# A change to a kernel

A Trainium2 kernel in Tile for eight cores. Each change is traced through the code before it is run; then its result is given, and at the end why.

## The inputs

From the reference program:

~~~python
D_MODEL = 1024
BATCH = 1
SEQ = 1024
DEPTH = 1
SSD_D_INNER = 1024
SSD_HEAD_DIM = 64
SSD_HEADS = SSD_D_INNER // SSD_HEAD_DIM
SSD_GROUPS = 2
SSD_D_STATE = 128
SSD_CONV = 4
SSD_CHUNK = 128
SSD_CONV_DIM = SSD_D_INNER + 2 * SSD_GROUPS * SSD_D_STATE
SSD_NORM_EPS = 1e-5
DA_HEADS = 8
DA_HEAD_DIM = 64
DA_WIDTH = DA_HEADS * 2 * DA_HEAD_DIM
ROPE_THETA = 500000.0
ROPE_DIM = DA_HEAD_DIM // 4
Q_BLOCK = 128
SUBLN_EPS = 1e-5
D_FF = 2816
FFN_CONV = 3
N_BRANCH = 2
NORM_EPS = 1e-6
IN_SPLITS = (
    SSD_D_INNER,
    SSD_D_INNER + SSD_CONV_DIM,
    SSD_D_INNER + SSD_CONV_DIM + SSD_HEADS,
    SSD_D_INNER + SSD_CONV_DIM + SSD_HEADS + DA_WIDTH,
    SSD_D_INNER + SSD_CONV_DIM + SSD_HEADS + 2 * DA_WIDTH,
    SSD_D_INNER + SSD_CONV_DIM + SSD_HEADS + 3 * DA_WIDTH,
)
IN_WIDTH = SSD_D_INNER + SSD_CONV_DIM + SSD_HEADS + 3 * DA_WIDTH + N_BRANCH * D_MODEL
kernel_name = 'hybrid_ssd_diffattn_gated_convffn'
~~~

The reference program's inputs, by name, type and shape, before any split over the cores:

~~~text
x: bfloat16 [1, 1024, 1024]
c: bfloat16 [1, 1024]
w_ada: bfloat16 [1, 1024, 6144]
b_ada: bfloat16 [1, 6144]
pre_norm1_w: bfloat16 [1, 1024]
w_in: bfloat16 [1, 1024, 7696]
conv_ssd_w: bfloat16 [1, 4, 1536]
conv_ssd_b: bfloat16 [1, 1536]
dt_bias: bfloat16 [1, 16]
a_log: bfloat16 [1, 16]
d_skip: bfloat16 [1, 16]
ssd_norm_w: bfloat16 [1, 1024]
w_ssd_o: bfloat16 [1, 1024, 1024]
lambda_q1: bfloat16 [1, 64]
lambda_k1: bfloat16 [1, 64]
lambda_q2: bfloat16 [1, 64]
lambda_k2: bfloat16 [1, 64]
subln_w: bfloat16 [1, 128]
w_attn_o: bfloat16 [1, 1024, 1024]
w_out: bfloat16 [1, 1024, 1024]
post_norm1_w: bfloat16 [1, 1024]
pre_norm2_w: bfloat16 [1, 1024]
w_up: bfloat16 [1, 1024, 5632]
conv_ffn_w: bfloat16 [1, 3, 5632]
conv_ffn_b: bfloat16 [1, 5632]
w_down: bfloat16 [1, 2816, 1024]
post_norm2_w: bfloat16 [1, 1024]
~~~

## The kernel

This version passes the check below. Parts that the changes do not touch are left out, as marked.

~~~python
import numpy as np
import ml_dtypes
import concourse.bass as bass
import concourse.tile as tile
from concourse import mybir
AF = mybir.ActivationFunctionType
ALU = mybir.AluOpType
BF = mybir.dt.bfloat16
F32 = mybir.dt.float32
AX = mybir.AxisListType.X
ALL = [list(range(8))]
NEG = -1.0e30
def input_shard_spec():
    return {}
def _const_bf():
    p = np.arange(128)
    ident = np.eye(128)
    u = (p[:, None] <= p[None, :]).astype(np.float32)
    sl = (p[:, None] > p[None, :]).astype(np.float32)
    mq = np.where(p[None, :] > p[:, None], NEG, 0.0)
    mk = np.where(p[:, None] > p[None, :], NEG, 0.0)
    ones = np.ones((128, 128))
    return np.concatenate([ident, u, sl, mq, mk, ones], axis=1).astype(ml_dtypes.bfloat16)
def _const_q():
    p = np.zeros((128, 128))
    for s in range(2):
        for j in range(8):
            p[64 * s + 8 + j, 64 * s + j] = -1.0
            p[64 * s + j, 64 * s + 8 + j] = 1.0
    pos = np.arange(1024, dtype=np.float32)
    inv = np.power(np.float32(500000.0), -np.arange(0, 16, 2, dtype=np.float32) / np.float32(16.0)).astype(np.float32)
    ang = (inv[:, None] * pos[None, :]).astype(np.float32)
    co, si = np.ones((128, 1024)), np.zeros((128, 1024))
    for s in range(2):
        for j in range(2):
            co[64 * s + 8 * j:64 * s + 8 * j + 8] = np.cos(ang)
            si[64 * s + 8 * j:64 * s + 8 * j + 8] = np.sin(ang)
    return np.concatenate([p, co, si], axis=1).astype(ml_dtypes.bfloat16)
def kernel(tc, ins, outs):
    nc = tc.nc
    V, S, G, T, Y = nc.vector, nc.scalar, nc.gpsimd, nc.tensor, nc.sync
    out = outs[0]
    pid = nc.partition_id()
    def dep(inst, on):
        tc.add_manual_dep(
            inst.ins, on.ins.name,
            mybir.DependencyInfo(mybir.DependencyClass.Sync, mybir.DependencyReason.DATA),
            reason="stream")
    chain = []
    def stream(out_ap, in_ap, depth=3):
        i = Y.dma_start(out=out_ap, in_=in_ap)
        if len(chain) >= depth:
            dep(i, chain[-depth])
        chain.append(i)
        return i
    with tc.sbuf_pool(name="c", bufs=1) as cp, tc.sbuf_pool(name="w", bufs=1) as wp, \
            tc.sbuf_pool(name="t", bufs=2) as tp, tc.psum_pool(name="ps", bufs=3) as pp:
        def ps(shape, dt=F32, name="ps"):
            return pp.tile(shape, dt, tag="ps", name=name, bufs=3)
        def ps2(name="S"):
            return pp.tile([128, 1024], F32, tag="S", name=name, bufs=2)
        TAGS = {"qb": ("pT", 4), "qr": ("pT", 4), "b512": ("pT", 4), "jk5": ("jk", 2)}
        def tt(shape, dt, name, bufs=2):
            tag, bufs = TAGS.get(name, (name, bufs))
            return tp.tile(shape, dt, tag=tag, name=name, bufs=bufs)
        R2 = 54 * 1024
        PR = R2
        P2 = PR + 32 * 1024
        HR = P2 + 40 * 1024
        def at(shape, dt, name, off):
            return wp.tile(shape, dt, name=name, offset=off)
        ada1 = at([128, 8, 256], BF, "ada1", 0)
        xt = [at([128, 1024], BF, f"xt{i}", 4096 + 2048 * i) for i in range(8)]
        wbc = at([128, 8, 512], BF, "wbc", 20480)
        wqkv = at([128, 8, 386], BF, "wqkv", 28672)
# ... lines 76 to 78 left out
        ada2 = at([128, 8, 512], BF, "ada2", 46 * 1024)
        wso = at([128, 8, 1024], BF, "wso", PR)
        wao = at([128, 8, 1024], BF, "wao", PR + 16384)
        wout = at([128, 8, 1024], BF, "wout", 36 * 1024)
# ... lines 83 to 88 left out
        dgx = [at([128, 128], BF, f"dg{i}", 45184 + 256 * i) for i in range(7)] + [cp.tile([128, 128], BF, name="dg7")]
# ... lines 90 to 106 left out
        cq = at([128, 2048], BF, "cq", B0 + 4096)
# ... lines 108 to 112 left out
        hT = at([128, 8, 1027], BF, "hT", HR)
        x1 = at([128, 1024], F32, "x1", HR)
        yn = at([128, 8, 128], BF, "yn", HR + 4096)
        ms_ = at([128, 8, 128], BF, "ms_", HR + 6144)
        mT = at([128, 8, 128], BF, "mT", HR + 8192)
        x1b = at([128, 1024], BF, "x1b", HR + 10240)
        hT2 = at([128, 8, 130], BF, "hT2", HR + 12288)
        x2 = at([128, 1024], BF, "x2", HR + 14368)
        w_ada = ins["w_ada"][0]
        w_in = ins["w_in"][0]
        w_up = ins["w_up"][0]
        xd_ = ins["x"][0]
        def kp(ap):
            return ap.rearrange("(k p) n -> p k n", p=128)
        def r128(v):
            return v.rearrange("(k p) -> k p", p=128)
        crow = cp.tile([8, 128], BF, name="crow")
        S.dma_start(out=crow[:], in_=r128(ins["c"][0]))
        cb = cp.tile([128, 768], BF, name="cb")
        S.dma_start(out=cb[:], in_=nc.inline_tensor(_const_bf(), name="cbf")[:, :])
        IDN, U, SL, MQ, MK, ONE = [cb[:, 128 * i:128 * i + 128] for i in range(6)]
        t1 = cp.tile([106, 128], BF, name="t1")
        S.dma_start(out=t1[8:16, :], in_=r128(ins["pre_norm1_w"][0]))
        S.dma_start(out=t1[24:72, :], in_=r128(ins["b_ada"][0]))
        stream(ada1[:], kp(w_ada[:, bass.ds(pid * 256, 256)]))
        for i in range(8):
            stream(xt[i][:], xd_[128 * i:128 * i + 128, :], 4)
        def rows(dst, src):
            Y.dma_start(out=dst, in_=src)
        rows(t1[0:8, :], r128(ins["c"][0]))
        rows(t1[16:24, :], r128(ins["pre_norm2_w"][0]))
        rows(t1[72:76, :], r128(ins["conv_ssd_b"][0, 1024:1536]))
        for j in range(4):
            rows(t1[76 + 4 * j:80 + 4 * j, :], r128(ins["conv_ssd_w"][0, j, 1024:1536]))
        rows(t1[92:93, :], ins["conv_ssd_b"][:, bass.ds(pid * 128, 128)])
        rows(t1[93:97, :], ins["conv_ssd_w"][0, :, bass.ds(pid * 128, 128)])
        rows(t1[97:105, :], r128(ins["ssd_norm_w"][0]))
        rows(t1[105:106, :], ins["subln_w"][:, :])
        for j, o in enumerate((2576, 3600, 4624)):
            stream(wqkv[:, :, 128 * j:128 * j + 128], kp(w_in[:, bass.ds(pid * 128 + o, 128)]))
        stream(wqkv[:, :, 384:386], kp(w_in[:, bass.ds(pid * 2 + 2560, 2)]))
        pq_ = cp.tile([128, 128], BF, name="pq_")
        cqd = nc.inline_tensor(_const_q(), name="cqd")
        Y.dma_start(out=pq_[:], in_=cqd[:, 0:128])
        Y.dma_start(out=cq[:], in_=cqd[:, 128:2176])
        lamv = cp.tile([128, 4, 64], BF, name="lamv")
        for j, n in enumerate(("lambda_q1", "lambda_k1", "lambda_q2", "lambda_k2")):
            Y.dma_start(out=lamv[:, j, :], in_=ins[n][0, :].partition_broadcast(128))
        dtv = cp.tile([128, 2, 2], BF, name="dtv")
        Y.dma_start(out=dtv[:, 0, :], in_=ins["dt_bias"][0, bass.ds(pid * 2, 2)].partition_broadcast(128))
        Y.dma_start(out=dtv[:, 1, :], in_=ins["a_log"][0, bass.ds(pid * 2, 2)].partition_broadcast(128))
        stream(wbc[:], kp(w_in[:, 2048:2560]))
        stream(wxs[:], kp(w_in[:, bass.ds(pid * 128 + 1024, 128)]))
        dsk = cp.tile([128, 1], BF, name="dsk")
        for h in range(2):
            Y.dma_start(out=dsk[64 * h:64 * h + 64, :], in_=ins["d_skip"][0, bass.ds(pid * 2 + h, 1)].partition_broadcast(64))
        stream(wz[:], kp(w_in[:, bass.ds(pid * 128, 128)]))
        for j, o in enumerate((5648, 6672)):
            stream(wg[:, :, 128 * j:128 * j + 128], kp(w_in[:, bass.ds(pid * 128 + o, 128)]))
        pn_w = cp.tile([16, 128], BF, name="pn_w")
        rows(pn_w[0:8, :], r128(ins["post_norm1_w"][0]))
        rows(pn_w[8:16, :], r128(ins["post_norm2_w"][0]))
        t2 = cp.tile([88, 128], BF, name="t2")
        t3 = cp.tile([88, 128], BF, name="t3")
        for j in range(2):
            rows(t2[44 * j:44 * j + 44, :], r128(ins["conv_ffn_w"][0, j]))
        rows(t3[0:44, :], r128(ins["conv_ffn_w"][0, 2]))
        rows(t3[44:88, :], r128(ins["conv_ffn_b"][0]))
        stream(ada2[:], kp(w_ada[:, bass.ds(pid * 512 + 2048, 512)]))
        xo = cp.tile([128, 1024], BF, name="xo")
        stream(xo[:], xd_[bass.ds(pid * 128, 128), :])
        def ld(w, n, depth=2):
            for q in range(4):
                stream(w[:, 2 * q:2 * q + 2, :], kp(ins[n][0][256 * q:256 * q + 256, :]), depth)
        def ld_up(i, depth=2):
            o = 256 * (i // 2) + 2816 * (i % 2)
            stream(wup[i][:], kp(w_up[:, o:o + 256]), depth)
        def ld_dn(i):
            stream(wdn[i][:], kp(ins["w_down"][0][256 * i:256 * i + 256, :]))
        ld(wso, "w_ssd_o")
        ld(wao, "w_attn_o")
        nhalf = cp.tile([128, 8], F32, name="nhalf")
        V.memset(nhalf[:], -0.5)
        def rsqrt(dst, src, scale, eps, name):
            n = src.shape[-1]
            tmp = tt([128, n], F32, "rs" + name)
            V.tensor_scalar(tmp[:], src, scale, eps, ALU.mult, ALU.add)
            G.tensor_tensor(dst, tmp[:], nhalf[:, 0:n], ALU.pow)
        pc = ps([128, 8], BF)
        T.transpose(pc[:], crow[:], IDN[0:8, 0:8])
        ct = cp.tile([128, 8], F32, name="ct")
        V.tensor_copy(ct[:], pc[:])
        cth = cp.tile([128, 8], F32, name="cth")
        S.activation(cth[:], ct[:], AF.Tanh, scale=0.5)
        cs0 = cp.tile([128, 8], F32, name="cs0")
        V.scalar_tensor_tensor(cs0[:], cth[:], 1.0, ct[:], ALU.add, ALU.mult)
        csl = cp.tile([128, 8], BF, name="csl")
        V.tensor_scalar(csl[:], cs0[:], 0.5, None, ALU.mult)
        def modvec(wt, nb, name):
            pm = ps([128, nb])
            for j in range(nb):
                for k in range(8):
                    T.matmul(pm[:, j:j + 1], lhsT=wt[:, k, 128 * j:128 * j + 128], rhs=csl[:, k:k + 1], start=k == 0, stop=k == 7)
            ms = cp.tile([128, nb], F32, name="ms" + name)
            V.tensor_copy(ms[:], pm[:])
            mg = cp.tile([128, 8, nb], F32, name="mg" + name)
            with tc.collective(replica_groups=ALL, shared_outs=[mg[:]], sems=1) as cc:
                inc = cc.remote_dma_broadcast_einops(mg[:], ms[:], remote_sem=cc.sems[0], repeat="R p f -> S p R f")
                cc.wait_inc(cc.sems[0], inc, acquire=[mg[:]])
            return mg[:].rearrange("p r j -> p (r j)")
        m1 = modvec(ada1, 2, "1")
        pt0 = ps([128, 72], BF)
        T.transpose(pt0[:], t1[0:72, :], IDN[0:72, 0:72])
        PT0 = cp.tile([128, 72], F32, name="PT0")
        V.tensor_copy(PT0[:], pt0[:])
        sh1 = cp.tile([128, 8], F32, name="sh1")
        A1 = cp.tile([128, 8], F32, name="A1")
        ssx = cp.tile([128, 8], F32, name="ssx")
        rsx = cp.tile([128, 8], F32, name="rsx")
        V.memset(hT[:, :, 0:3], 0.0)
        for g in range(2):
            for i in range(4 * g, 4 * g + 4):
                jk = tt([128, 1024], BF, "jk")
                if i % 2 == 0:
                    S.activation(jk[:], xt[i][:], AF.Square, accum_out=ssx[:, i:i + 1])
                else:
                    V.scalar_tensor_tensor(jk[:], xt[i][:], 1.0, xt[i][:], ALU.mult, ALU.mult, accum_out=ssx[:, i:i + 1])
                if i % 2 == 1:
                    rsqrt(rsx[:, i - 1:i + 1], ssx[:, i - 1:i + 1], 1.0 / 1024, 1e-6, "x")
                    for j in (i - 1, i):
                        V.tensor_scalar(dgx[j][:], IDN, rsx[:, j:j + 1], None, ALU.mult)
            if g == 0:
                V.tensor_tensor(sh1[:], m1[:, 0:8], PT0[:, 24:32], ALU.add)
                V.tensor_tensor(A1[:], m1[:, 8:16], PT0[:, 32:40], ALU.add)
                V.scalar_tensor_tensor(A1[:], A1[:], 1.0, PT0[:, 8:16], ALU.add, ALU.mult)
            for k in range(8):
                if k % 4 == 0:
                    big = ps2()
                px = big[:, 512 * (k % 2):512 * (k % 2) + 512] if k % 4 < 2 else ps([128, 512])
                for i in range(4):
                    T.matmul(px[:, 128 * i:128 * i + 128], lhsT=xt[4 * g + i][:, 128 * k:128 * k + 128], rhs=dgx[4 * g + i][:], start=True, stop=True)
                dst = hT[:, k, 3 + 512 * g:3 + 512 * g + 512]
                if k % 2 == 0:
                    S.activation(dst, px[:, 0:512], AF.Identity, bias=sh1[:, k:k + 1], scale=A1[:, k:k + 1])
                else:
                    V.tensor_scalar(dst, px[:, 0:512], A1[:, k:k + 1], sh1[:, k:k + 1], ALU.mult, ALU.add)
        pt = ps([128, 106], BF)
        T.transpose(pt[:], t1[:], IDN[0:106, 0:106])
        PT1 = cp.tile([128, 106], F32, name="PT1")
        V.tensor_copy(PT1[:], pt[:])
        hw = cp.tile([128, 25], F32, name="hw")
        V.tensor_scalar(hw[:], PT1[:, 72:97], 0.5, None, ALU.mult)
        def qk_half(j, g):
            dst = (qT, kT)[j]
            sl_ = slice(512 * g, 512 * g + 512)
            p_ = ps([128, 512])
            for k in range(8):
                T.matmul(p_[:], lhsT=wqkv[:, k, 128 * j:128 * j + 128], rhs=hT[:, k, 3 + 512 * g:515 + 512 * g], start=k == 0, stop=k == 7)
            qb = tt([128, 512], BF, "qb")
            S.activation(qb[:], p_[:], AF.Copy, scale=0.125 if j == 0 else 1.0)
            p2_ = ps([128, 512])
            T.matmul(p2_[:], lhsT=pq_[:], rhs=qb[:], start=True, stop=True)
            qr = tt([128, 512], BF, "qr")
            V.tensor_tensor(qr[:], p2_[:], cq[:, 1024 + 512 * g:1536 + 512 * g], ALU.mult)
            V.tensor_tensor(dst[:, sl_], qb[:], cq[:, sl_], ALU.mult)
            V.tensor_tensor(dst[:, sl_], dst[:, sl_], qr[:], ALU.add)
        dtr = cp.tile([128, 8, 2], F32, name="dtr")
        def v_tiles(i0, n):
            p_ = ps([128, 3, 130])
            for i in range(n):
                for k in range(8):
                    t0 = 3 + 128 * (i0 + i)
                    T.matmul(p_[:, i, :], lhsT=hT[:, k, t0:t0 + 128], rhs=wqkv[:, k, 256:386], start=k == 0, stop=k == 7)
            S.copy(va[:, i0:i0 + n, :], p_[:, 0:n, 0:128])
            V.tensor_copy(dtr[:, i0:i0 + n, :], p_[:, 0:n, 128:130])
        V.memset(xr[:, 0:3], 0.0)
        def xs_half(g):
            px = ps([128, 512])
            for k in range(8):
                T.matmul(px[:], lhsT=wxs[:, k, :], rhs=hT[:, k, 3 + 512 * g:515 + 512 * g], start=k == 0, stop=k == 7)
            S.copy(xr[:, 3 + 512 * g:515 + 512 * g], px[:])
            S.activation(xc[:, 512 * g:512 * g + 512], px[:], AF.Identity, bias=hw[:, 20:21], scale=hw[:, 24:25])
        def a2a(dst, src):
            with tc.collective(replica_groups=ALL, shared_outs=[dst], sems=1) as cc:
                inc = cc.remote_dma_broadcast_einops(dst, src, remote_sem=cc.sems[0], rearrange="R p S f -> S p R f")
                cc.wait_inc(cc.sems[0], inc, acquire=[dst])
        qk_half(0, 0)
        qk_half(1, 0)
        v_tiles(0, 3)
        qk_half(0, 1)
        qk_half(1, 1)
        V.tensor_copy(hTo[:], hT[:, :, bass.ds(pid * 128, 131)])
        for b2 in range(2):
            pb = ps([128, 2, 131])
# ... lines 307 to 315 left out
        bct = cp.tile([128, 4, 128], BF, name="bct")
        S.activation(bct[:], bcx[:], AF.Tanh)
        bcs = cp.tile([128, 4, 128], BF, name="bcs")
# ... lines 319 to 328 left out
        v_tiles(3, 3)
        v_tiles(6, 2)
        xs_half(1)
        for i in range(9):
            ld_up(i)
        lj = cp.tile([128, 64], F32, name="lj")
        ls = cp.tile([128, 2], F32, name="ls")
        for j in range(2):
            V.scalar_tensor_tensor(lj[:], lamv[:, 2 * j, :], 1.0, lamv[:, 2 * j + 1, :], ALU.mult, ALU.mult, accum_out=ls[:, j:j + 1])
        le = cp.tile([128, 2], F32, name="le")
        S.activation(le[:], ls[:], AF.Exp)
        lamc = cp.tile([128, 2], F32, name="lamc")
        V.memset(lamc[:, 0:1], 1.0)
        V.scalar_tensor_tensor(lamc[:, 1:2], le[:, 1:2], -0.2, le[:, 0:1], ALU.add, ALU.subtract)
        av = cp.tile([128, 2], F32, name="av")
        S.activation(av[:], dtv[:, 1, :], AF.Exp)
        sub8 = cp.tile([128, 1], F32, name="sub8")
        V.tensor_scalar(sub8[:], PT1[:, 105:106], 0.8, None, ALU.mult)
        asend = cp.tile([128, 8, 128], BF, name="asend")
        att = {}
# ... lines 349 to 370 left out
        def sC(i):
            pr, dg = att[i]
            if i % 4 == 3:
                att["o"] = pp.tile([128, 4, 128], F32, tag="o", name="po", bufs=1)
# ... lines 375 to 400 left out
        def sD(i):
            pt2 = ps([128, 128], BF)
            T.transpose(pt2[:], att[i][:], IDN)
            V.tensor_scalar(asend[:, i, :], pt2[:], sub8[:], None, ALU.mult)
        dt = cp.tile([128, 8, 2], F32, name="dt")
        la = cp.tile([128, 8, 2], F32, name="la")
        de = cp.tile([128, 2, 8, 2], F32, name="de")
        pv = [cp.tile([128, 128], F32, name=f"pv{j}") for j in range(2)]
        dD = cp.tile([128, 128], BF, name="dD")
        dskf = cp.tile([128, 1], F32, name="dskf")
        yrecv = cp.tile([128, 8, 128], BF, name="yrecv")
        grecv = cp.tile([128, 8, 2, 128], BF, name="grecv")
        GB = cp.tile([128, 2, 1024], BF, name="GB")
        CF = cp.tile([128, 4, 44], F32, name="CF")
        A2 = cp.tile([128, 8], F32, name="A2")
        mod2 = cp.tile([128, 32], F32, name="mod2")
        sh2 = mod2[:, 8:16]
        def f_dt():
# ... lines 419 to 422 left out
            lab = cp.tile([128, 8, 2], BF, name="lab")
# ... lines 424 to 430 left out
        def f_conv():
            for tap in range(3):
                V.scalar_tensor_tensor(xc[:], xr[:, tap:tap + 1024], hw[:, 21 + tap:22 + tap], xc[:], ALU.mult, ALU.add)
            S.activation(xth[:], xc[:], AF.Tanh)
            V.scalar_tensor_tensor(xsT[:], xth[:], 1.0, xc[:], ALU.add, ALU.mult)
            V.tensor_copy(dskf[:], dsk[:])
            V.tensor_scalar(dD[:], IDN, dskf[:], None, ALU.mult)
        def f_z(g):
            pz = ps([128, 512])
            for k in range(8):
                T.matmul(pz[:], lhsT=wz[:, k, :], rhs=hT[:, k, 3 + 512 * g:515 + 512 * g], start=k == 0, stop=k == 7)
            zt = tt([128, 512], F32, "f512", 3)
            S.activation(zt[:], pz[:], AF.Tanh, scale=0.5)
            V.scalar_tensor_tensor(sz[:, 512 * g:512 * g + 512], zt[:], 1.0, pz[:], ALU.add, ALU.mult)
        def f_ea():
            V.tensor_copy(lax[:], att["lab"][:].unsqueeze(3).to_broadcast([128, 8, 2, 64]))
            for g in range(2):
                pe = ps([128, 512])
                for c in range(4):
                    T.matmul(pe[:, 128 * c:128 * c + 128], lhsT=lax[:, 4 * g + c].rearrange("p h d -> p (h d)"), rhs=U, start=True, stop=True)
                S.activation(eaT[:, 512 * g:512 * g + 512], pe[:], AF.Exp)
        def f_dec(h):
            for g in range(2):
                pe = ps([128, 4, 128])
                for c in range(4):
                    am = tt([128, 128], BF, "am", 4)
                    G.tensor_scalar(am[:], SL, la[:, 4 * g + c, h:h + 1], None, ALU.mult)
                    T.matmul(pe[:, c, :], lhsT=am[:], rhs=U, start=True, stop=True)
                S.activation(dec[:, h, 4 * g:4 * g + 4, :], pe[:], AF.Exp)
        def f_xt():
            pxt = ps([128, 8, 128], BF)
            for c in range(8):
                T.transpose(pxt[:, c, :], xsT[:, 128 * c:128 * c + 128], IDN)
            V.tensor_tensor(xdt[:], pxt[:].rearrange("p c (h d) -> p (c h) d", h=2), dt[:].rearrange("p c h -> p (c h)").unsqueeze(2).to_broadcast([128, 16, 64]), ALU.mult)
            V.tensor_tensor(xde[:], xdt[:], de[:, 0].rearrange("p c h -> p (c h)").unsqueeze(2).to_broadcast([128, 16, 64]), ALU.mult)
        def f_cb():
            for g in range(2):
                pcb = ps([128, 4, 128])
                for c in range(4):
                    T.matmul(pcb[:, c, :], lhsT=brecv[:, 4 * g + c, 0, :], rhs=brecv[:, 4 * g + c, 1, :], start=True, stop=True)
                V.tensor_tensor(cbm[:, 4 * g:4 * g + 4, :], pcb[:], U.unsqueeze(1).to_broadcast([128, 4, 128]), ALU.mult)
        def f_wt():
            for h in range(2):
                V.tensor_tensor(dec[:, h], cbm[:], dec[:, h], ALU.mult)
        def f_state():
            V.memset(pvb[:, 0, :], 0.0)
            for g in range(2):
# ... lines 478 to 483 left out
                for c in range(4):
# ... lines 485 to 493 left out
                    G.tensor_copy(pvb[:, cc_ + 1, :], new[:])
        def f_y(g):
            p1 = ps([128, 512])
            p2 = ps([128, 512])
            T.matmul(p1[:], lhsT=dD[:], rhs=xsT[:, 512 * g:512 * g + 512], start=True, stop=False)
            for c in range(4):
                cc_ = 4 * g + c
                for h in range(2):
                    T.matmul(p1[64 * h:64 * h + 64, 128 * c:128 * c + 128], lhsT=xdt[:, 2 * cc_ + h, :], rhs=dec[:, h, cc_, :], start=False, stop=c == 3)
                T.matmul(p2[:, 128 * c:128 * c + 128], lhsT=pvb[:, cc_, :], rhs=brecv[:, cc_, 1, :], start=True, stop=True)
            ya = tt([128, 512], F32, "f512", 3)
            V.tensor_tensor(ya[:], p2[:], eaT[:, 512 * g:512 * g + 512], ALU.mult)
            V.tensor_tensor(ya[:], ya[:], p1[:], ALU.add)
            V.scalar_tensor_tensor(ysend[:, 4 * g:4 * g + 4, :].rearrange("p a b -> p (a b)"), ya[:], 0.5, sz[:, 512 * g:512 * g + 512], ALU.mult, ALU.mult)
            if g == 1:
                a2a(yrecv[:], ysend[:])
        def f_gate(a, g):
            pg = ps([128, 512])
            for k in range(8):
                T.matmul(pg[:], lhsT=wg[:, k, 128 * a:128 * a + 128], rhs=hT[:, k, 3 + 512 * g:515 + 512 * g], start=k == 0, stop=k == 7)
            S.activation(gsend[:, 4 * g:4 * g + 4, a, :], pg[:].rearrange("p (r t) -> p r t", r=4), AF.Tanh, scale=0.5)
            if a == 1 and g == 1:
                a2a(grecv[:].rearrange("p r a t -> p r (a t)"), gsend[:].rearrange("p r a t -> p r (a t)"))
                V.tensor_scalar(grecv[:], grecv[:], 0.5, 0.5, ALU.mult, ALU.add)
        def f_mod2():
            att["m2"] = modvec(ada2, 4, "2")
            ld(wout, "w_out")
        def f_gb():
            m2 = att["m2"]
            V.tensor_tensor(mod2[:], m2, PT1[:, 40:72], ALU.add)
            V.scalar_tensor_tensor(A2[:], mod2[:, 16:24], 1.0, PT1[:, 16:24], ALU.add, ALU.mult)
            ppn = ps([128, 16], BF)
            T.transpose(ppn[:], pn_w[:], IDN[0:16, 0:16])
            g12 = cp.tile([128, 16], BF, name="g12")
            V.tensor_tensor(g12[:, 0:8], mod2[:, 0:8], ppn[:, 0:8], ALU.mult)
            V.tensor_tensor(g12[:, 8:16], mod2[:, 24:32], ppn[:, 8:16], ALU.mult)
            pgr = ps([16, 128], BF)
            T.transpose(pgr[:], g12[:], IDN)
            gr = cp.tile([16, 128], BF, name="gr")
            V.tensor_copy(gr[:], pgr[:])
            for a in range(2):
                for hf in range(2):
                    pgb = ps([128, 512])
                    for c in range(4):
                        j = 8 * a + 4 * hf + c
                        T.matmul(pgb[:, 128 * c:128 * c + 128], lhsT=IDN[0:16, j:j + 1].to_broadcast([16, 128]), rhs=gr[:], start=True, stop=True)
                    S.copy(GB[:, a, 512 * hf:512 * hf + 512], pgb[:])
            for j, t_ in enumerate((t2, t3)):
                pcf = ps([128, 88], BF)
                T.transpose(pcf[:], t_[:], IDN[0:88, 0:88])
                V.tensor_copy(CF[:, 2 * j:2 * j + 2, :].rearrange("p a b -> p (a b)"), pcf[:])
        def f_yn():
            y2 = tt([128, 8, 128], BF, "jk")
            V.tensor_tensor(y2[:], yrecv[:], yrecv[:], ALU.mult)
# ... lines 548 to 555 left out
            for g in range(2):
                V.tensor_scalar(dgy[:, g, :], IDN, yrs[:, g:g + 1], None, ALU.mult)
                T.matmul(py[:, g, :], lhsT=ONE, rhs=dgy[:, g, :], start=True, stop=True)
            for r in range(8):
                V.scalar_tensor_tensor(yn[:, r, :], yrecv[:, r, :], PT1[:, 97 + r:98 + r], py[:, r // 4, :], ALU.mult, ALU.mult)
        def f_so(hf):
            pz = ps([128, 4, 128])
            for c in range(4):
                for r in range(8):
                    T.matmul(pz[:, c, :], lhsT=wso[:, r, 512 * hf + 128 * c:512 * hf + 128 * c + 128], rhs=yn[:, r, :], start=r == 0, stop=r == 7)
            V.tensor_tensor(ms_[:, 4 * hf:4 * hf + 4, :], pz[:], grecv[:, 4 * hf:4 * hf + 4, 0, :], ALU.mult)
        fill = [
            lambda: f_z(0), f_ea, lambda: f_z(1), lambda: f_dec(0), lambda: f_gate(0, 0), lambda: f_dec(1),
            f_xt, lambda: f_gate(0, 1), f_cb, lambda: f_gate(1, 0), f_wt, f_state, lambda: f_gate(1, 1),
            lambda: f_y(0), lambda: f_y(1), f_mod2, f_gb, f_yn, lambda: f_so(0), lambda: f_so(1)]
        n_fill = [0]
        def more(n):
            for _ in range(n):
                if n_fill[0] < len(fill):
                    fill[n_fill[0]]()
                    n_fill[0] += 1
# ... lines 577 to 590 left out
        arecv = cp.tile([128, 8, 128], BF, name="arecv")
        a2a(arecv[:], asend[:])
        more(len(fill))
        for i in range(9, 19):
            ld_up(i, 3)
        pm = ps2()
        for hf in range(2):
            p_a = ps([128, 4, 128])
            for c in range(4):
                for r in range(8):
                    T.matmul(p_a[:, c, :], lhsT=wao[:, r, 512 * hf + 128 * c:512 * hf + 128 * c + 128], rhs=arecv[:, r, :], start=r == 0, stop=r == 7)
            mb = tt([128, 4, 128], BF, "b512")
            gsl = slice(4 * hf, 4 * hf + 4)
            V.tensor_tensor(mb[:], p_a[:], grecv[:, gsl, 1, :], ALU.mult)
            V.tensor_tensor(mT[:, gsl, :], mb[:], ms_[:, gsl, :], ALU.add)
        for i in range(19, 22):
            ld_up(i, 3)
        for i in range(5):
            ld_dn(i)
        def row_rsqrt(halves, name):
            st = tt([128, 2], F32, "st" + name)
            for hf in range(2):
                jk = tt([128, 512], BF, "jk5")
                S.activation(jk[:], halves[hf], AF.Square, accum_out=st[:, hf:hf + 1])
            sm = tt([128, 1], F32, "sm" + name)
            V.tensor_tensor(sm[:], st[:, 0:1], st[:, 1:2], ALU.add)
            r = tt([128, 1], F32, "r" + name)
            rsqrt(r[:], sm[:], 1.0 / 1024, 1e-6, name)
            return r
        for hf in range(2):
            for r in range(8):
                T.matmul(pm[:, 512 * hf:512 * hf + 512], lhsT=mT[:, r, :], rhs=wout[:, r, 512 * hf:512 * hf + 512], start=r == 0, stop=r == 7)
        for i in range(5, 9):
            ld_dn(i)
        rm = row_rsqrt([pm[:, 0:512], pm[:, 512:1024]], "m")
        for hf in range(2):
            sl_ = slice(512 * hf, 512 * hf + 512)
            xa = tt([128, 512], F32, "f512", 3)
            V.scalar_tensor_tensor(xa[:], pm[:, sl_], rm[:], GB[:, 0, sl_], ALU.mult, ALU.mult)
            V.tensor_tensor(x1[:, sl_], xa[:], xo[:, sl_], ALU.add)
        r2 = row_rsqrt([x1[:, 0:512], x1[:, 512:1024]], "h")
        for hf in range(2):
            V.tensor_copy(x1b[:, 512 * hf:512 * hf + 512], x1[:, 512 * hf:512 * hf + 512])
        dg2 = cp.tile([128, 128], BF, name="dg2")
        V.tensor_scalar(dg2[:], IDN, r2[:], None, ALU.mult)
        for hf in range(2):
            ph = ps([128, 4, 128])
            for c in range(4):
                k = 4 * hf + c
                T.matmul(ph[:, c, :], lhsT=x1b[:, 128 * k:128 * k + 128], rhs=dg2[:], start=True, stop=True)
            for c in range(4):
                k = 4 * hf + c
                if c % 2 == 0:
                    S.activation(hT2[:, k, 2:130], ph[:, c, :], AF.Identity, bias=sh2[:, k:k + 1], scale=A2[:, k:k + 1])
                else:
                    V.tensor_scalar(hT2[:, k, 2:130], ph[:, c, :], A2[:, k:k + 1], sh2[:, k:k + 1], ALU.mult, ALU.add)
        hs = cp.tile([128, 8, 2], BF, name="hs")
        V.tensor_copy(hs[:], hT2[:, :, 128:130])
        hal = cp.tile([128, 9, 16], BF, name="hal")
        V.memset(hal[:, 0, :], 0.0)
        hsf = hs[:].rearrange("p k t -> p (k t)")
        with tc.collective(replica_groups=ALL, shared_outs=[hal[:, 1:9, :]], sems=1) as cc:
            inc = cc.remote_dma_broadcast_einops(hal[:, 1:9, :], hsf, remote_sem=cc.sems[0], repeat="R p f -> S p R f")
            cc.wait_inc(cc.sems[0], inc, acquire=[hal[:, 1:9, :]])
        pdn = ps2()
        pus = {}
        def up(b):
            pu = pus[b] = ps([128, 2, 130])
            for a in range(2):
                wt = wup[2 * (b // 2) + a]
                for k in range(8):
                    T.matmul(pu[:, a, 2:130], lhsT=wt[:, k, 128 * (b % 2):128 * (b % 2) + 128], rhs=hT2[:, k, 2:130], start=k == 0, stop=k == 7)
        def up_halo(b):
            pu = pus[b]
            for a in range(2):
                wt = wup[2 * (b // 2) + a]
                for k in range(8):
                    T.matmul(pu[:, a, 0:2], lhsT=wt[:, k, 128 * (b % 2):128 * (b % 2) + 128], rhs=hT2[:, k, 0:2], start=k == 0, stop=k == 7)
        def up_all(b):
            pu = pus[b] = ps([128, 2, 130])
            for a in range(2):
                wt = wup[2 * (b // 2) + a]
                for k in range(8):
                    T.matmul(pu[:, a, :], lhsT=wt[:, k, 128 * (b % 2):128 * (b % 2) + 128], rhs=hT2[:, k, :], start=k == 0, stop=k == 7)
# ... lines 675 to 685 left out
        def down(b):
            for hf in range(2):
                T.matmul(pdn[:, 512 * hf:512 * hf + 512], lhsT=fT[:, b, :], rhs=wdn[b // 2][:, b % 2, 512 * hf:512 * hf + 512], start=b == 0, stop=b == 21)
# ... lines 689 to 694 left out
        ld_dn(9)
        ld_dn(10)
        for b in range(3, 22):
            up_all(b)
            conv(b)
            down(b - 3)
        for b in range(19, 22):
            down(b)
        rf = row_rsqrt([pdn[:, 0:512], pdn[:, 512:1024]], "f")
        for hf in range(2):
            sl_ = slice(512 * hf, 512 * hf + 512)
            xa = tt([128, 512], F32, "f512", 3)
            V.scalar_tensor_tensor(xa[:], pdn[:, sl_], rf[:], GB[:, 1, sl_], ALU.mult, ALU.mult)
            V.tensor_tensor(x2[:, sl_], xa[:], x1[:, sl_], ALU.add)
        with tc.collective(replica_groups=ALL, shared_outs=[og[:]], sems=1) as cc:
            inc = cc.remote_dma_broadcast_einops(og[:], x2[:], remote_sem=cc.sems[0], repeat="R p f -> S p R f")
            cc.wait_inc(cc.sems[0], inc, acquire=[og[:]])
        Y.dma_start(out=out[0].rearrange("(r p) f -> p r f", p=128), in_=og[:])
~~~

## The check

Each version is built for the chip and then run in the instruction-level simulator with its race detector on. The run must end, and the outputs must be finite and agree with the reference within bounds. A version can fail by a data race, a semaphore race, a deadlock, NaN or inf, wrong values, a read of memory that it has not written, or a refusal by the build. The simulator fills memory that was never written with NaN and refuses most reads of bytes that still belong to an earlier tile. Tile gives a tile its slot at its first write; tiles of one tag take their slots in the order in which the code first writes them, while other ready work may be reordered; a deadlock over slots is found when the kernel is built.

## Change 1, to the kernel above

~~~diff
--- before.py
+++ after.py
@@ -128,6 +128,8 @@
             return v.rearrange("(k p) -> k p", p=128)
         crow = cp.tile([8, 128], BF, name="crow")
         S.dma_start(out=crow[:], in_=r128(ins["c"][0]))
+        xo = cp.tile([128, 1024], BF, name="xo")
+        stream(xo[:], xd_[bass.ds(pid * 128, 128), :])
         cb = cp.tile([128, 768], BF, name="cb")
         S.dma_start(out=cb[:], in_=nc.inline_tensor(_const_bf(), name="cbf")[:, :])
         IDN, U, SL, MQ, MK, ONE = [cb[:, 128 * i:128 * i + 128] for i in range(6)]
@@ -137,50 +139,20 @@
         stream(ada1[:], kp(w_ada[:, bass.ds(pid * 256, 256)]))
         for i in range(8):
             stream(xt[i][:], xd_[128 * i:128 * i + 128, :], 4)
-        def rows(dst, src):
-            Y.dma_start(out=dst, in_=src)
-        rows(t1[0:8, :], r128(ins["c"][0]))
-        rows(t1[16:24, :], r128(ins["pre_norm2_w"][0]))
-        rows(t1[72:76, :], r128(ins["conv_ssd_b"][0, 1024:1536]))
-        for j in range(4):
-            rows(t1[76 + 4 * j:80 + 4 * j, :], r128(ins["conv_ssd_w"][0, j, 1024:1536]))
-        rows(t1[92:93, :], ins["conv_ssd_b"][:, bass.ds(pid * 128, 128)])
-        rows(t1[93:97, :], ins["conv_ssd_w"][0, :, bass.ds(pid * 128, 128)])
-        rows(t1[97:105, :], r128(ins["ssd_norm_w"][0]))
-        rows(t1[105:106, :], ins["subln_w"][:, :])
-        for j, o in enumerate((2576, 3600, 4624)):
+        for j, o in enumerate((2576, 3600)):
             stream(wqkv[:, :, 128 * j:128 * j + 128], kp(w_in[:, bass.ds(pid * 128 + o, 128)]))
-        stream(wqkv[:, :, 384:386], kp(w_in[:, bass.ds(pid * 2 + 2560, 2)]))
         pq_ = cp.tile([128, 128], BF, name="pq_")
         cqd = nc.inline_tensor(_const_q(), name="cqd")
         Y.dma_start(out=pq_[:], in_=cqd[:, 0:128])
-        Y.dma_start(out=cq[:], in_=cqd[:, 128:2176])
-        lamv = cp.tile([128, 4, 64], BF, name="lamv")
-        for j, n in enumerate(("lambda_q1", "lambda_k1", "lambda_q2", "lambda_k2")):
-            Y.dma_start(out=lamv[:, j, :], in_=ins[n][0, :].partition_broadcast(128))
-        dtv = cp.tile([128, 2, 2], BF, name="dtv")
-        Y.dma_start(out=dtv[:, 0, :], in_=ins["dt_bias"][0, bass.ds(pid * 2, 2)].partition_broadcast(128))
-        Y.dma_start(out=dtv[:, 1, :], in_=ins["a_log"][0, bass.ds(pid * 2, 2)].partition_broadcast(128))
+        stream(cq[:], cqd[:, 128:2176])
+        stream(wqkv[:, :, 256:384], kp(w_in[:, bass.ds(pid * 128 + 4624, 128)]))
+        stream(wqkv[:, :, 384:386], kp(w_in[:, bass.ds(pid * 2 + 2560, 2)]))
         stream(wbc[:], kp(w_in[:, 2048:2560]))
         stream(wxs[:], kp(w_in[:, bass.ds(pid * 128 + 1024, 128)]))
-        dsk = cp.tile([128, 1], BF, name="dsk")
-        for h in range(2):
-            Y.dma_start(out=dsk[64 * h:64 * h + 64, :], in_=ins["d_skip"][0, bass.ds(pid * 2 + h, 1)].partition_broadcast(64))
+        stream(ada2[:], kp(w_ada[:, bass.ds(pid * 512 + 2048, 512)]))
         stream(wz[:], kp(w_in[:, bass.ds(pid * 128, 128)]))
         for j, o in enumerate((5648, 6672)):
             stream(wg[:, :, 128 * j:128 * j + 128], kp(w_in[:, bass.ds(pid * 128 + o, 128)]))
-        pn_w = cp.tile([16, 128], BF, name="pn_w")
-        rows(pn_w[0:8, :], r128(ins["post_norm1_w"][0]))
-        rows(pn_w[8:16, :], r128(ins["post_norm2_w"][0]))
-        t2 = cp.tile([88, 128], BF, name="t2")
-        t3 = cp.tile([88, 128], BF, name="t3")
-        for j in range(2):
-            rows(t2[44 * j:44 * j + 44, :], r128(ins["conv_ffn_w"][0, j]))
-        rows(t3[0:44, :], r128(ins["conv_ffn_w"][0, 2]))
-        rows(t3[44:88, :], r128(ins["conv_ffn_b"][0]))
-        stream(ada2[:], kp(w_ada[:, bass.ds(pid * 512 + 2048, 512)]))
-        xo = cp.tile([128, 1024], BF, name="xo")
-        stream(xo[:], xd_[bass.ds(pid * 128, 128), :])
         def ld(w, n, depth=2):
             for q in range(4):
                 stream(w[:, 2 * q:2 * q + 2, :], kp(ins[n][0][256 * q:256 * q + 256, :]), depth)
@@ -204,47 +176,47 @@
         V.tensor_copy(ct[:], pc[:])
         cth = cp.tile([128, 8], F32, name="cth")
         S.activation(cth[:], ct[:], AF.Tanh, scale=0.5)
-        cs0 = cp.tile([128, 8], F32, name="cs0")
-        V.scalar_tensor_tensor(cs0[:], cth[:], 1.0, ct[:], ALU.add, ALU.mult)
         csl = cp.tile([128, 8], BF, name="csl")
-        V.tensor_scalar(csl[:], cs0[:], 0.5, None, ALU.mult)
-        def modvec(wt, nb, name):
+        V.scalar_tensor_tensor(csl[:], cth[:], 1.0, ct[:], ALU.add, ALU.mult)
+        def modvec(wt, nb, name, extra=None):
+            nt = nb + (extra is not None)
+            ms = cp.tile([128, nt], F32, name="ms" + name)
+            if extra is not None:
+                extra(ms[:, nb:nt])
             pm = ps([128, nb])
             for j in range(nb):
                 for k in range(8):
                     T.matmul(pm[:, j:j + 1], lhsT=wt[:, k, 128 * j:128 * j + 128], rhs=csl[:, k:k + 1], start=k == 0, stop=k == 7)
-            ms = cp.tile([128, nb], F32, name="ms" + name)
-            V.tensor_copy(ms[:], pm[:])
-            mg = cp.tile([128, 8, nb], F32, name="mg" + name)
+            V.tensor_scalar(ms[:, 0:nb], pm[:], 0.5, None, ALU.mult)
+            mg = cp.tile([128, 8, nt], F32, name="mg" + name)
             with tc.collective(replica_groups=ALL, shared_outs=[mg[:]], sems=1) as cc:
                 inc = cc.remote_dma_broadcast_einops(mg[:], ms[:], remote_sem=cc.sems[0], repeat="R p f -> S p R f")
                 cc.wait_inc(cc.sems[0], inc, acquire=[mg[:]])
-            return mg[:].rearrange("p r j -> p (r j)")
-        m1 = modvec(ada1, 2, "1")
+            return mg
+        def own_scale(dst):
+            ssx = cp.tile([128, 1], F32, name="ssx")
+            jk = tt([128, 1024], BF, "jk")
+            S.activation(jk[:], xo[:], AF.Square, accum_out=ssx[:])
+            rsqrt(dst, ssx[:], 1.0 / 1024, 1e-6, "x")
+        m1 = modvec(ada1, 2, "1", own_scale)
         pt0 = ps([128, 72], BF)
         T.transpose(pt0[:], t1[0:72, :], IDN[0:72, 0:72])
         PT0 = cp.tile([128, 72], F32, name="PT0")
         V.tensor_copy(PT0[:], pt0[:])
+        wu = ps([128, 512])
+        for _ in range(12):
+            T.matmul(wu[:], lhsT=IDN, rhs=cb[:, 0:512], start=True, stop=True)
+        V.memset(hT[:, :, 0:3], 0.0)
         sh1 = cp.tile([128, 8], F32, name="sh1")
         A1 = cp.tile([128, 8], F32, name="A1")
-        ssx = cp.tile([128, 8], F32, name="ssx")
-        rsx = cp.tile([128, 8], F32, name="rsx")
-        V.memset(hT[:, :, 0:3], 0.0)
+        for j in range(4):
+            V.tensor_scalar(dgx[j][:], IDN, m1[:, j, 2:3], None, ALU.mult)
+        V.tensor_tensor(sh1[:].rearrange("p (r j) -> p r j", j=2), m1[:, 0:4, 0:2], PT0[:, 24:32].rearrange("p (r j) -> p r j", j=2), ALU.add)
+        V.tensor_tensor(A1[:].rearrange("p (r j) -> p r j", j=2), m1[:, 4:8, 0:2], PT0[:, 32:40].rearrange("p (r j) -> p r j", j=2), ALU.add)
+        V.scalar_tensor_tensor(A1[:], A1[:], 1.0, PT0[:, 8:16], ALU.add, ALU.mult)
+        for j in range(4, 8):
+            V.tensor_scalar(dgx[j][:], IDN, m1[:, j, 2:3], None, ALU.mult)
         for g in range(2):
-            for i in range(4 * g, 4 * g + 4):
-                jk = tt([128, 1024], BF, "jk")
-                if i % 2 == 0:
-                    S.activation(jk[:], xt[i][:], AF.Square, accum_out=ssx[:, i:i + 1])
-                else:
-                    V.scalar_tensor_tensor(jk[:], xt[i][:], 1.0, xt[i][:], ALU.mult, ALU.mult, accum_out=ssx[:, i:i + 1])
-                if i % 2 == 1:
-                    rsqrt(rsx[:, i - 1:i + 1], ssx[:, i - 1:i + 1], 1.0 / 1024, 1e-6, "x")
-                    for j in (i - 1, i):
-                        V.tensor_scalar(dgx[j][:], IDN, rsx[:, j:j + 1], None, ALU.mult)
-            if g == 0:
-                V.tensor_tensor(sh1[:], m1[:, 0:8], PT0[:, 24:32], ALU.add)
-                V.tensor_tensor(A1[:], m1[:, 8:16], PT0[:, 32:40], ALU.add)
-                V.scalar_tensor_tensor(A1[:], A1[:], 1.0, PT0[:, 8:16], ALU.add, ALU.mult)
             for k in range(8):
                 if k % 4 == 0:
                     big = ps2()
@@ -256,20 +228,51 @@
                     S.activation(dst, px[:, 0:512], AF.Identity, bias=sh1[:, k:k + 1], scale=A1[:, k:k + 1])
                 else:
                     V.tensor_scalar(dst, px[:, 0:512], A1[:, k:k + 1], sh1[:, k:k + 1], ALU.mult, ALU.add)
+        def rows(dst, src):
+            G.dma_start(out=dst, in_=src)
+        rows(t1[0:8, :], r128(ins["c"][0]))
+        rows(t1[16:24, :], r128(ins["pre_norm2_w"][0]))
+        rows(t1[72:76, :], r128(ins["conv_ssd_b"][0, 1024:1536]))
+        for j in range(4):
+            rows(t1[76 + 4 * j:80 + 4 * j, :], r128(ins["conv_ssd_w"][0, j, 1024:1536]))
+        rows(t1[92:93, :], ins["conv_ssd_b"][:, bass.ds(pid * 128, 128)])
+        rows(t1[93:97, :], ins["conv_ssd_w"][0, :, bass.ds(pid * 128, 128)])
+        rows(t1[97:105, :], r128(ins["ssd_norm_w"][0]))
+        rows(t1[105:106, :], ins["subln_w"][:, :])
+        lamv = cp.tile([128, 4, 64], BF, name="lamv")
+        for j, n in enumerate(("lambda_q1", "lambda_k1", "lambda_q2", "lambda_k2")):
+            rows(lamv[:, j, :], ins[n][0, :].partition_broadcast(128))
+        dtv = cp.tile([128, 2, 2], BF, name="dtv")
+        rows(dtv[:, 0, :], ins["dt_bias"][0, bass.ds(pid * 2, 2)].partition_broadcast(128))
+        rows(dtv[:, 1, :], ins["a_log"][0, bass.ds(pid * 2, 2)].partition_broadcast(128))
+        dsk = cp.tile([128, 1], BF, name="dsk")
+        for h in range(2):
+            rows(dsk[64 * h:64 * h + 64, :], ins["d_skip"][0, bass.ds(pid * 2 + h, 1)].partition_broadcast(64))
+        pn_w = cp.tile([16, 128], BF, name="pn_w")
+        rows(pn_w[0:8, :], r128(ins["post_norm1_w"][0]))
+        rows(pn_w[8:16, :], r128(ins["post_norm2_w"][0]))
+        t2 = cp.tile([88, 128], BF, name="t2")
+        t3 = cp.tile([88, 128], BF, name="t3")
+        for j in range(2):
+            rows(t2[44 * j:44 * j + 44, :], r128(ins["conv_ffn_w"][0, j]))
+        rows(t3[0:44, :], r128(ins["conv_ffn_w"][0, 2]))
+        rows(t3[44:88, :], r128(ins["conv_ffn_b"][0]))
         pt = ps([128, 106], BF)
         T.transpose(pt[:], t1[:], IDN[0:106, 0:106])
         PT1 = cp.tile([128, 106], F32, name="PT1")
         V.tensor_copy(PT1[:], pt[:])
         hw = cp.tile([128, 25], F32, name="hw")
         V.tensor_scalar(hw[:], PT1[:, 72:97], 0.5, None, ALU.mult)
-        def qk_half(j, g):
+        def qk_proj(j, g):
+            p_ = ps2()
+            for k in range(8):
+                T.matmul(p_[:, 0:512], lhsT=wqkv[:, k, 128 * j:128 * j + 128], rhs=hT[:, k, 3 + 512 * g:515 + 512 * g], start=k == 0, stop=k == 7)
+            qb = tt([128, 512], BF, "qb")
+            S.activation(qb[:], p_[:, 0:512], AF.Copy, scale=0.125 if j == 0 else 1.0)
+            return qb
+        def qk_rot(j, g, qb):
             dst = (qT, kT)[j]
             sl_ = slice(512 * g, 512 * g + 512)
-            p_ = ps([128, 512])
-            for k in range(8):
-                T.matmul(p_[:], lhsT=wqkv[:, k, 128 * j:128 * j + 128], rhs=hT[:, k, 3 + 512 * g:515 + 512 * g], start=k == 0, stop=k == 7)
-            qb = tt([128, 512], BF, "qb")
-            S.activation(qb[:], p_[:], AF.Copy, scale=0.125 if j == 0 else 1.0)
             p2_ = ps([128, 512])
             T.matmul(p2_[:], lhsT=pq_[:], rhs=qb[:], start=True, stop=True)
             qr = tt([128, 512], BF, "qr")
@@ -296,11 +299,15 @@
             with tc.collective(replica_groups=ALL, shared_outs=[dst], sems=1) as cc:
                 inc = cc.remote_dma_broadcast_einops(dst, src, remote_sem=cc.sems[0], rearrange="R p S f -> S p R f")
                 cc.wait_inc(cc.sems[0], inc, acquire=[dst])
-        qk_half(0, 0)
-        qk_half(1, 0)
+        q0 = qk_proj(0, 0)
+        k0 = qk_proj(1, 0)
+        qk_rot(0, 0, q0)
+        q1 = qk_proj(0, 1)
+        qk_rot(1, 0, k0)
+        k1 = qk_proj(1, 1)
+        qk_rot(0, 1, q1)
         v_tiles(0, 3)
-        qk_half(0, 1)
-        qk_half(1, 1)
+        qk_rot(1, 1, k1)
         V.tensor_copy(hTo[:], hT[:, :, bass.ds(pid * 128, 131)])
         for b2 in range(2):
             pb = ps([128, 2, 131])
@@ -329,6 +336,7 @@
         v_tiles(3, 3)
         v_tiles(6, 2)
         xs_half(1)
+        m2_ = modvec(ada2, 4, "2")
         for i in range(9):
             ld_up(i)
         lj = cp.tile([128, 64], F32, name="lj")
@@ -515,18 +523,15 @@
             if a == 1 and g == 1:
                 a2a(grecv[:].rearrange("p r a t -> p r (a t)"), gsend[:].rearrange("p r a t -> p r (a t)"))
                 V.tensor_scalar(grecv[:], grecv[:], 0.5, 0.5, ALU.mult, ALU.add)
-        def f_mod2():
-            att["m2"] = modvec(ada2, 4, "2")
-            ld(wout, "w_out")
         def f_gb():
-            m2 = att["m2"]
+            m2 = m2_[:].rearrange("p r j -> p (r j)")
             V.tensor_tensor(mod2[:], m2, PT1[:, 40:72], ALU.add)
             V.scalar_tensor_tensor(A2[:], mod2[:, 16:24], 1.0, PT1[:, 16:24], ALU.add, ALU.mult)
             ppn = ps([128, 16], BF)
             T.transpose(ppn[:], pn_w[:], IDN[0:16, 0:16])
             g12 = cp.tile([128, 16], BF, name="g12")
-            V.tensor_tensor(g12[:, 0:8], mod2[:, 0:8], ppn[:, 0:8], ALU.mult)
-            V.tensor_tensor(g12[:, 8:16], mod2[:, 24:32], ppn[:, 8:16], ALU.mult)
+            V.scalar_tensor_tensor(g12[:, 0:8], mod2[:, 0:8], 32.0, ppn[:, 0:8], ALU.mult, ALU.mult)
+            V.scalar_tensor_tensor(g12[:, 8:16], mod2[:, 24:32], 32.0, ppn[:, 8:16], ALU.mult, ALU.mult)
             pgr = ps([16, 128], BF)
             T.transpose(pgr[:], g12[:], IDN)
             gr = cp.tile([16, 128], BF, name="gr")
@@ -564,10 +569,15 @@
                 for r in range(8):
                     T.matmul(pz[:, c, :], lhsT=wso[:, r, 512 * hf + 128 * c:512 * hf + 128 * c + 128], rhs=yn[:, r, :], start=r == 0, stop=r == 7)
             V.tensor_tensor(ms_[:, 4 * hf:4 * hf + 4, :], pz[:], grecv[:, 4 * hf:4 * hf + 4, 0, :], ALU.mult)
+        def f_early():
+            for i in range(9, 13):
+                ld_up(i)
+        def f_wout():
+            ld(wout, "w_out")
         fill = [
             lambda: f_z(0), f_ea, lambda: f_z(1), lambda: f_dec(0), lambda: f_gate(0, 0), lambda: f_dec(1),
-            f_xt, lambda: f_gate(0, 1), f_cb, lambda: f_gate(1, 0), f_wt, f_state, lambda: f_gate(1, 1),
-            lambda: f_y(0), lambda: f_y(1), f_mod2, f_gb, f_yn, lambda: f_so(0), lambda: f_so(1)]
+            f_xt, lambda: f_gate(0, 1), f_cb, lambda: f_gate(1, 0), f_wt, f_state, lambda: f_gate(1, 1), f_wout,
+            lambda: f_y(0), lambda: f_y(1), f_early, f_gb, f_yn, lambda: f_so(0), lambda: f_so(1)]
         n_fill = [0]
         def more(n):
             for _ in range(n):
@@ -591,21 +601,28 @@
         arecv = cp.tile([128, 8, 128], BF, name="arecv")
         a2a(arecv[:], asend[:])
         more(len(fill))
-        for i in range(9, 19):
-            ld_up(i, 3)
         pm = ps2()
+        first = None
         for hf in range(2):
             p_a = ps([128, 4, 128])
             for c in range(4):
                 for r in range(8):
-                    T.matmul(p_a[:, c, :], lhsT=wao[:, r, 512 * hf + 128 * c:512 * hf + 128 * c + 128], rhs=arecv[:, r, :], start=r == 0, stop=r == 7)
+                    i = T.matmul(p_a[:, c, :], lhsT=wao[:, r, 512 * hf + 128 * c:512 * hf + 128 * c + 128], rhs=arecv[:, r, :], start=r == 0, stop=r == 7)
+                    first = first or i
             mb = tt([128, 4, 128], BF, "b512")
             gsl = slice(4 * hf, 4 * hf + 4)
             V.tensor_tensor(mb[:], p_a[:], grecv[:, gsl, 1, :], ALU.mult)
             V.tensor_tensor(mT[:, gsl, :], mb[:], ms_[:, gsl, :], ALU.add)
+            for r in range(4 * hf, 4 * hf + 4):
+                for h2 in range(2):
+                    T.matmul(pm[:, 512 * h2:512 * h2 + 512], lhsT=mT[:, r, :], rhs=wout[:, r, 512 * h2:512 * h2 + 512], start=r == 0, stop=r == 7)
+        for i in range(13, 19):
+            ld_up(i, 3)
+            if i == 13:
+                dep(chain[-1], first)
         for i in range(19, 22):
             ld_up(i, 3)
-        for i in range(5):
+        for i in range(9):
             ld_dn(i)
         def row_rsqrt(halves, name):
             st = tt([128, 2], F32, "st" + name)
@@ -613,26 +630,29 @@
                 jk = tt([128, 512], BF, "jk5")
                 S.activation(jk[:], halves[hf], AF.Square, accum_out=st[:, hf:hf + 1])
             sm = tt([128, 1], F32, "sm" + name)
-            V.tensor_tensor(sm[:], st[:, 0:1], st[:, 1:2], ALU.add)
+            V.tensor_scalar(sm[:], st[:, 0:1], st[:, 1:2], 1024e-6, ALU.add, ALU.add)
             r = tt([128, 1], F32, "r" + name)
-            rsqrt(r[:], sm[:], 1.0 / 1024, 1e-6, name)
+            G.tensor_tensor(r[:], sm[:], nhalf[:, 0:1], ALU.pow)
             return r
+        rm = row_rsqrt([pm[:, 0:512], pm[:, 512:1024]], "m")
+        xas = []
         for hf in range(2):
-            for r in range(8):
-                T.matmul(pm[:, 512 * hf:512 * hf + 512], lhsT=mT[:, r, :], rhs=wout[:, r, 512 * hf:512 * hf + 512], start=r == 0, stop=r == 7)
-        for i in range(5, 9):
-            ld_dn(i)
-        rm = row_rsqrt([pm[:, 0:512], pm[:, 512:1024]], "m")
+            xa = tt([128, 512], F32, "f512", 3)
+            V.tensor_tensor(xa[:], pm[:, 512 * hf:512 * hf + 512], GB[:, 0, 512 * hf:512 * hf + 512], ALU.mult)
+            xas.append(xa)
         for hf in range(2):
             sl_ = slice(512 * hf, 512 * hf + 512)
-            xa = tt([128, 512], F32, "f512", 3)
-            V.scalar_tensor_tensor(xa[:], pm[:, sl_], rm[:], GB[:, 0, sl_], ALU.mult, ALU.mult)
-            V.tensor_tensor(x1[:, sl_], xa[:], xo[:, sl_], ALU.add)
-        r2 = row_rsqrt([x1[:, 0:512], x1[:, 512:1024]], "h")
+            V.scalar_tensor_tensor(x1b[:, sl_], xas[hf][:], rm[:], xo[:, sl_], ALU.mult, ALU.add)
+        st2 = tt([128, 2], F32, "sth")
         for hf in range(2):
-            V.tensor_copy(x1b[:, 512 * hf:512 * hf + 512], x1[:, 512 * hf:512 * hf + 512])
+            jk = tt([128, 512], BF, "jk5")
+            S.activation(jk[:], x1b[:, 512 * hf:512 * hf + 512], AF.Square, accum_out=st2[:, hf:hf + 1])
+        sm2 = tt([128, 1], F32, "smh")
+        V.tensor_scalar(sm2[:], st2[:, 0:1], st2[:, 1:2], 1024e-6, ALU.add, ALU.add)
+        r2 = tt([128, 1], F32, "rh")
+        G.tensor_tensor(r2[:], sm2[:], nhalf[:, 0:1], ALU.pow)
         dg2 = cp.tile([128, 128], BF, name="dg2")
-        V.tensor_scalar(dg2[:], IDN, r2[:], None, ALU.mult)
+        V.tensor_scalar(dg2[:], IDN, r2[:], 32.0, ALU.mult, ALU.mult)
         for hf in range(2):
             ph = ps([128, 4, 128])
             for c in range(4):
@@ -644,6 +664,9 @@
                     S.activation(hT2[:, k, 2:130], ph[:, c, :], AF.Identity, bias=sh2[:, k:k + 1], scale=A2[:, k:k + 1])
                 else:
                     V.tensor_scalar(hT2[:, k, 2:130], ph[:, c, :], A2[:, k:k + 1], sh2[:, k:k + 1], ALU.mult, ALU.add)
+        for hf in range(2):
+            sl_ = slice(512 * hf, 512 * hf + 512)
+            V.scalar_tensor_tensor(x1[:, sl_], xas[hf][:], rm[:], xo[:, sl_], ALU.mult, ALU.add)
         hs = cp.tile([128, 8, 2], BF, name="hs")
         V.tensor_copy(hs[:], hT2[:, :, 128:130])
         hal = cp.tile([128, 9, 16], BF, name="hal")
@@ -701,11 +724,14 @@
         for b in range(19, 22):
             down(b)
         rf = row_rsqrt([pdn[:, 0:512], pdn[:, 512:1024]], "f")
+        xas = []
+        for hf in range(2):
+            xa = tt([128, 512], F32, "f512", 3)
+            V.tensor_tensor(xa[:], pdn[:, 512 * hf:512 * hf + 512], GB[:, 1, 512 * hf:512 * hf + 512], ALU.mult)
+            xas.append(xa)
         for hf in range(2):
             sl_ = slice(512 * hf, 512 * hf + 512)
-            xa = tt([128, 512], F32, "f512", 3)
-            V.scalar_tensor_tensor(xa[:], pdn[:, sl_], rf[:], GB[:, 1, sl_], ALU.mult, ALU.mult)
-            V.tensor_tensor(x2[:, sl_], xa[:], x1[:, sl_], ALU.add)
+            V.scalar_tensor_tensor(x2[:, sl_], xas[hf][:], rf[:], x1[:, sl_], ALU.mult, ALU.add)
         with tc.collective(replica_groups=ALL, shared_outs=[og[:]], sems=1) as cc:
             inc = cc.remote_dma_broadcast_einops(og[:], x2[:], remote_sem=cc.sems[0], repeat="R p f -> S p R f")
             cc.wait_inc(cc.sems[0], inc, acquire=[og[:]])
~~~

### Trace

1. Hunks in order.
   - `xo` and its stream move to the front of the Y queue.
   - Load hunk: the `rows` helper and its loads leave this place; `cq` becomes a stream, `wqkv` is split, `ada2` moves forward.
   - `modvec` hunk: drops `cs0`, folds 0.5 into the evacuation of `pm`, gains `extra`; `own_scale` is new; `wu` takes a "ps" slot; `dgx`, `sh1`, `A1` now come from the gathered `m1`.
   - After the `hT` loop: `rows` reappears on G, with `lamv`, `dtv`, `dsk`, `pn_w`, `t2`, `t3`. `qk_half` splits into `qk_proj` (tag "S") and `qk_rot`.
   - Call order is q0, k0, rotations interleaved; `modvec(ada2, 4, "2")` follows `xs_half(1)`.
   - `f_gb`: factor 32 in `g12`. Fill list: `f_wout`, `f_early`.
   - Tail: `pm` accumulates inside the `hf` loop; `ld_up(13)` gets a dependency; `row_rsqrt` drops a scale; `x1b`, `x1`, `x2` are rebuilt from `xas`.

2. `xo` first. `stream(xo[:], ...)` runs after `stream` and `chain` are defined; the chain is empty, so no dependency is added. `own_scale` reads `xo` with S after that write, and Tile tracks the edge. The core's own 128 rows give one scale per partition, so slot r of the gather holds row tile r's scale. `dgx[j]` takes `m1[:, j, 2:3]`, which matches `xt[j]`.

3. `modvec`. `csl` is now (tanh + 1)·c, twice SiLU; `V.tensor_scalar(ms[:, 0:nb], pm[:], 0.5, ...)` restores it. For "1", nt = 3: `ms1` is [128, 3], with column 2 written by `rsqrt(dst, ...)` and columns 0:2 by V, so every sent byte is written. `mg1` is [128, 8, 3]. Columns 0..1023 of the modulation are cores 0 to 3, two blocks each: r = 0..3, j = 0..1 gives sh1[2r + j]; `m1[:, 4:8, 0:2]` gives A1. Shapes [128, 4, 2] agree on both sides. For "2", nt = 4, and flattening in `f_gb` gives 32 columns against `PT1[:, 40:72]`.

4. Moved loads: who writes `t1` before its first read? Writers in program order after the change:
   - `S.dma_start(out=t1[8:16, :], ...)`
   - `S.dma_start(out=t1[24:72, :], ...)`
   - then, only after the `hT` loop, `rows(t1[0:8, :], ...)`, `rows(t1[16:24, :], ...)` and rows 72 to 105.

   The first read stays ahead of those: `T.transpose(pt0[:], t1[0:72, :], IDN[0:72, 0:72])`. It covers partitions 0..71. Written by then: 8..15 and 24..71, which is 8 + 48 = 56 of 72. Partitions 0..7 and 16..23 have no writer. Before the change both were loaded by `rows` ahead of this line.

5. Can anything fill those 16 partitions first? `t1` comes from `cp.tile([106, 128], ...)` and no memset of it is printed; the lines from its creation to the transpose are all printed. Could the scheduler place the G loads ahead of the transpose? In program order they write bytes that an earlier instruction reads, so Tile holds them behind the transpose as a write after a read. They cannot come first. That only fixes the wrong side: the read meets unwritten bytes on every schedule.

6. Does it matter that only `PT0[:, 8:16]`, `[24:32]` and `[32:40]` are used? The TensorE page of the Trainium skill describes the transpose as a matmul with the identity as the other operand, in transpose mode. If products were summed, the NaN rows would spoil every column; if values pass through, NaN sits in columns 0..7 and 16..23 of `pt0`, and `V.tensor_copy(PT0[:], pt0[:])` reads them. Either way the instruction's operand includes memory never written. The unused columns do not excuse the read.

7. `wu`: twelve matmuls, lhsT [128, 128], rhs `cb[:, 0:512]`, one bank. Each starts its own group. Its values, -1e30 included, stay finite. No reader exists; the slot frees after the last matmul.

8. Slots of "pT" (4): q0, k0, qr and q1 take the four, then qr of `qk_rot(1, 0, k0)` needs one of them back. q0's readers are all in `qk_rot(0, 0, q0)`, earlier in code, so it releases. k1 and the last two qr tiles likewise take slots of tiles whose last readers stand earlier in code. No cycle. The four `ps2` tiles each release after one activation.

9. Other `rows` users: the full `T.transpose(pt[:], t1[:], ...)` follows all the G loads, and `lamv`, `dtv`, `dsk`, `pn_w`, `t2`, `t3` are read later than their writes. None casts on BF inputs. Plain loads are legal on the GpSimd queue.

10. Scale arithmetic: `row_rsqrt` now gives (sum + 1024e-6)^-0.5, one thirty-second of the old value. The 32 in `g12` covers `rm` and `rf`; `dg2` multiplies by 32 for `r2`. `st[:, 1:2]` as a pointer scalar beside an immediate is an F32 [P, 1], legal.

11. Tail: `pm` has two banks; for each h2, r = 0 starts and r = 7 stops across both `hf` trips, and no other group opens in those banks. `mT` slices 4·hf..4·hf+3 are written just before use. Two `xas` tiles fit the three "f512" slots. `x1` at HR..HR+4096 does not meet `x1b` or `hT2`. `dep(chain[-1], first)` points at an earlier matmul that does not need `wup[13]`.

12. `wout` spans 36 to 52 KiB and meets `ada2` at 46 KiB; its load now follows `modvec(ada2, ...)` in code, so the weights are read first. Some neighbouring offsets are left out and are not judged.

13. Weighing: the transforms elsewhere balance. The certain fault, early in the kernel and on every schedule, is the transpose of `t1[0:72, :]` with partitions 0..7 and 16..23 unwritten. Since NaN is what that memory holds, a NaN report is the nearby alternative, but the root is the read itself. The forecast is a refusal over reading never-written memory.

Verdict before the run: it reads memory that it has not written, or goes out of bounds (chance of passing: 4 in 100).

### Result

The version produced NaN or inf.

~~~text
concourse.bass_interp.WorkerFailure: Worker process crashed during simulation: 1 (exit code 1), 2 (exit code 1), 3 (exit code 1), 5 (exit code 1), 6 (exit code 1), 7 (exit code 1), 8 (exit code 1)
Worker 1 raised bass_rust.NonfiniteError: ps_284 has 2048 nan elements, 22.22222222222222%
(The other workers' errors are in this exception's `raised`, and on stderr.)
~~~

## Trying a fix

Steps 4 to 6 already found this fault. The tile `ps_284` is `pt0`, [128, 72]: 16 unwritten rows of `t1`, 0..7 and 16..23, give 16 × 128 = 2048 NaN of 9216, which is 22.22 %. Those rows need finite values before `T.transpose(pt0[:], t1[0:72, :], ...)`; a memset keeps the late `rows` loads.

~~~diff
--- before.py
+++ after.py
@@ -135,4 +135,5 @@
         IDN, U, SL, MQ, MK, ONE = [cb[:, 128 * i:128 * i + 128] for i in range(6)]
         t1 = cp.tile([106, 128], BF, name="t1")
+        V.memset(t1[0:24, :], 0.0)
         S.dma_start(out=t1[8:16, :], in_=r128(ins["pre_norm1_w"][0]))
         S.dma_start(out=t1[24:72, :], in_=r128(ins["b_ada"][0]))
~~~

The memset covers rows 0..23, the S load then overwrites 8..15, and rows 24..71 are loaded, so all 72 partitions are finite; `PT0` is used only in columns 8..15 and 24..39. The later G loads fill the real rows before the full transpose into `PT1`. No space is added, only a tracked write after write. The remaining risk is a fault later in the change, such as an overlap of `wup[9]` to `wup[12]` with unprinted offsets. Chance of passing: 80 in 100.

The patched version passed the check.

The run confirms that finite values in rows 0..23 of `t1` before the `pt0` transpose are enough; the patched version was not run on a chip. The memset removes the NaN and keeps the late `rows` loads. The columns that the 16 rows feed are read by nothing but the copy into `PT0`, whose columns 0..7 and 16..23 nobody uses, so where a transpose keeps each row in its own column the patch changes no used value and only quiets the check. It gives up a little freedom: the S load of rows 8..15 now waits for `V.memset(t1[0:24, :], 0.0)`. The feared overlap of `wup[9]` to `wup[12]` did not show. No other printed place needs the same mend.

## Why change 1 failed

The deciding rule is the check's own: never-written memory holds NaN, a transpose carries that NaN along, and the whole operand of the copy that then reads it counts, used columns or not. In the first kernel both missing row loads stood before the transpose on Y, which protected it.

On a chip the printed code shows no harm from the unused columns themselves, if a transpose keeps each row in its own column as it does in the simulator; a chip was not run.

The trace in hindsight. Steps 4 and 5 decided it, and they hold: two groups of rows have no writer before the read, and no schedule can bring the late loads ahead of it.

Step 13's "a refusal over reading never-written memory" is false as to the report: the simulator raised `NonfiniteError` over a PSUM tile. The cause named is the real one, and the step listed a NaN report as the alternative.

Step 6's open doubt is settled for the simulator: values pass through, since spreading would have made every element of `pt0` NaN. Step 12 left unseen offsets unjudged, as it said; the patched version passed with them.

To carry over. When loads of single rows are moved later, list for each earlier read of that tile which partitions are written by then, including rows whose results nobody uses: a transpose of the whole range carries their NaN into PSUM, where the simulator rejects a copy that reads it.
